# A change to a kernel

A Trainium2 kernel in Tile for eight cores. Each change is traced through the code before it is run; then its result is given, and at the end why.

## The inputs

From the reference program:

~~~python
D_MODEL = 1024
BATCH = 1
SEQ = 2048
DEPTH = 1
CHUNK = 64
GMLP_BLOCK = 128
SB_QBLOCK = 128
MIX_WIDTH = D_MODEL
WIDTH_A = MIX_WIDTH // 2
WIDTH_B = MIX_WIDTH - WIDTH_A
HEAD_DIM = 64
HEADS_A = WIDTH_A // HEAD_DIM
HEADS_B = WIDTH_B // HEAD_DIM
IN_WIDTH = 3 * WIDTH_A + 4 * WIDTH_B
DEEPNORM_ALPHA = (2 * DEPTH) ** 0.25
DEEPNORM_BETA = (8 * DEPTH) ** -0.25
LN_EPS = 1e-5
kernel_name = "hybrid_gmlp_stickbreaking_deepnorm_adaln"
_first_inputs = setup_float32
_narrow_inputs = setup_float32
_drawn_inputs = setup_float32
def setup_float32(seed: int = 0) -> dict:
    key = jax.random.key(0)
    ks = jax.random.split(key, 12)
    f32 = jnp.float32
    x = jax.random.normal(ks[0], (BATCH, SEQ, D_MODEL), f32)
    c = jax.random.normal(ks[1], (BATCH, D_MODEL), f32)
    w_ada = jax.random.normal(ks[2], (DEPTH, D_MODEL, 3 * D_MODEL), f32) * (0.1 * D_MODEL ** -0.5)
    b_ada = jax.random.normal(ks[3], (DEPTH, 3 * D_MODEL), f32) * 0.02
    w_in = jax.random.normal(ks[4], (DEPTH, D_MODEL, IN_WIDTH), f32) * D_MODEL ** -0.5
    ln_v_g = 1.0 + 0.02 * jax.random.normal(ks[5], (DEPTH, WIDTH_A), f32)
    ln_v_b = 0.02 * jax.random.normal(ks[6], (DEPTH, WIDTH_A), f32)
    w_spatial = jax.random.normal(ks[7], (DEPTH, HEADS_A, GMLP_BLOCK, GMLP_BLOCK), f32) * GMLP_BLOCK ** -0.5
    b_spatial = 1.0 + 0.02 * jax.random.normal(ks[8], (DEPTH, HEADS_A, GMLP_BLOCK), f32)
    w_out = jax.random.normal(ks[9], (DEPTH, MIX_WIDTH, D_MODEL), f32) * (MIX_WIDTH ** -0.5 * DEEPNORM_BETA)
    ln_g = 1.0 + 0.02 * jax.random.normal(ks[10], (DEPTH, D_MODEL), f32)
    ln_b = 0.02 * jax.random.normal(ks[11], (DEPTH, D_MODEL), f32)
    return {"x": x, "c": c, "w_ada": w_ada, "b_ada": b_ada, "w_in": w_in,
            "ln_v_g": ln_v_g, "ln_v_b": ln_v_b, "w_spatial": w_spatial, "b_spatial": b_spatial,
            "w_out": w_out, "ln_g": ln_g, "ln_b": ln_b}
def setup_float32(seed=0):
    import zlib
    import numpy as np
    out = dict(_first_inputs(seed))
    spreads = {}
    factors = {'b_ada': 4.771,
     'ln_v_g': 8.0,
     'ln_v_b': 8.0,
     'b_spatial': 8.0,
     'ln_g': 2.923,
     'ln_b': 2.83}
    for name, (base, spread) in spreads.items():
        noise = np.random.default_rng([zlib.crc32(name.encode()), seed]).standard_normal(out[name].shape)
        drawn = base * np.exp(spread * noise) if base else spread * noise
        out[name] = __import__('jax').numpy.asarray(drawn.astype(out[name].dtype))
    for name, factor in factors.items():
        out[name] = (out[name] * factor).astype(out[name].dtype)
    return out
def setup_float32(seed=0):
    out = dict(_narrow_inputs(seed))
    wider = {'ln_v_g': 6.09, 'ln_v_b': 5.61, 'b_spatial': 5.46, 'ln_g': 3.28, 'ln_b': 3.29}
    for name, times in wider.items():
        mean = out[name].mean()
        out[name] = (mean + times * (out[name] - mean)).astype(out[name].dtype)
    return out
def setup_float32(seed=0):
    import zlib
    import numpy as np
    out = dict(_drawn_inputs(seed))
    spreads = {}
    factors = {}
    for name, (base, spread) in spreads.items():
        noise = np.random.default_rng([zlib.crc32(name.encode()), seed]).standard_normal(out[name].shape)
        drawn = base * np.exp(spread * noise) if base else spread * noise
        out[name] = __import__('jax').numpy.asarray(drawn.astype(out[name].dtype))
    for name, factor in factors.items():
        out[name] = (out[name] * factor).astype(out[name].dtype)
    return out
def setup_inputs():
    return {k: jnp.asarray(v).astype(jnp.bfloat16) for k, v in setup_float32(0).items()}
~~~

## The kernel

This version passes the check below.

~~~python
import concourse.bass as bass
import concourse.tile as tile
from concourse import mybir
from concourse.libnrt import PhysicalAddress
from concourse.replica_groups import get_dma_mask_from_physical, logical_to_physical_core_id
BF = mybir.dt.bfloat16
F32 = mybir.dt.float32
I32 = mybir.dt.int32
AF = mybir.ActivationFunctionType
OP = mybir.AluOpType
AX = mybir.AxisListType
ET = mybir.EngineType
CHUNKS = [(0, 512), (512, 512), (1024, 512), (1536, 256), (1792, 256)]
EXCH = [
    (0, 1024, 1, 2, None),
    (1024, 512, 2, 1, None),
    (1536, 256, 3, 1, 0),
    (1792, 256, 4, 1, 32),
]
GROUPS = [list(range(8))]
ALPHA = 2.0 ** 0.25
ALPHA_HI = 1.1875
EPS = 1e-5
def input_shard_spec():
    ax = ("core_a", "core_b", "hbm")
    return {
        "w_ada": (None, None, ax),
        "b_ada": (None, ax),
        "ln_v_g": (None, ax),
        "ln_v_b": (None, ax),
        "w_spatial": (None, ax, None, None),
        "b_spatial": (None, ax, None),
    }
def to_rank0(tc, cc, sem, dst, src, acquire=None, count=1):
    for arm in tc.SwitchCoreId([ET.Pool]):
        me = arm.logical % 8
        phys = [logical_to_physical_core_id(arm.logical - me + r, arm.node_id_4) for r in range(8)]
        masks = [get_dma_mask_from_physical(p, phys[0]) for p in phys]
        pa = PhysicalAddress.from_phys(phys[0], node_id=arm.node_id_4)
        cc.remote_dma(dst[:, me, :], src, remote_sem=sem, pid=pa.pnc, routing_id=pa.rid, dma_engine_mask=masks[me])
        if me == 0 and acquire is not None:
            cc.wait_inc(sem, count * sum(m.bit_count() for m in masks), acquire=acquire)
def kernel(tc: tile.TileContext, ins: dict, outs: list) -> None:
    nc = tc.nc
    with (
        tc.sbuf_pool(name="const", bufs=1) as cp,
        tc.sbuf_pool(name="work", bufs=3) as wp,
        tc.psum_pool(name="ps", bufs=1) as pp,
        tc.manual_schedule(engines={ET.PE, ET.Activation, ET.DVE, ET.SP, ET.Pool}),
    ):
        body(tc, nc, ins, outs, cp, wp, pp)
def body(tc, nc, ins, outs, cp, wp, pp):
    out = outs[0]
    mm = nc.tensor.matmul
    dve = nc.vector
    act = nc.scalar
    x = ins["x"][0]
    w_in = ins["w_in"][0]
    w_out = ins["w_out"][0]
    early = tc.sbuf_pool(name="early", bufs=1)
    ep = early.__enter__()
    crow = cp.tile([8, 128], BF, name="crow")
    bada = cp.tile([3, 128], BF, name="bada")
    wada = ep.tile([128, 8, 384], BF, name="wada")
    nc.scalar.dma_start(out=crow[:], in_=ins["c"][0].rearrange("(k p) -> k p", p=128))
    nc.scalar.dma_start(out=bada[:], in_=ins["b_ada"][0].rearrange("(j p) -> j p", p=128))
    nc.sync.dma_start(out=wada[:], in_=ins["w_ada"][0].rearrange("(k p) n -> p k n", p=128))
    wt = ep.tile([128, 8, 448], BF, name="wt")
    w_in_v = w_in.rearrange("(k p) n -> p k n", p=128)
    def load_w(i, sec):
        return nc.sync.dma_start(out=wt[:, :, i * 64 : (i + 1) * 64], in_=w_in_v[:, :, bass.ds(pid * 64 + sec * 512, 64)])
    pid = nc.partition_id()
    xown = ep.tile([128, 4, 512], BF, name="xown")
    x_v = x.rearrange("(c t p) d -> p c t d", c=4, t=4)
    for c, n in ((0, 1), (1, 3)):
        nc.sync.dma_start(
            out=xown[:, c : c + n, :],
            in_=x_v[:, c : c + n, bass.ds(pid // 2, 1), bass.ds((pid % 2) * 512, 512)].rearrange("p c t d -> p (c t) d"),
        )
    load_w(0, 3)
    load_w(1, 4)
    ones = cp.tile([128, 128], BF, name="ones")
    dve.memset(ones[:], 1.0)
    ident = cp.tile([128, 128], BF, name="ident")
    nc.gpsimd.memset(ident[:], 0.0)
    nc.gpsimd.affine_select(out=ident[:], in_=ident[:], pattern=[[-1, 128]], compare_op=OP.not_equal,
                            fill=1.0, base=0, channel_multiplier=1)
    modall = cp.tile([128, 8, 3], F32, name="modall")
    xT = cp.tile([128, 4, 8, 512], BF, name="xT")
    ccx_ = tc.collective(replica_groups=GROUPS, shared_outs=[modall[:], xT[:]], sems=5)
    ccx = ccx_.__enter__()
    cs = cp.tile([128, 16, 32], BF, name="cs")
    nc.gpsimd.memset(cs[:], 1.0)
    nc.gpsimd.affine_select(out=cs[:], in_=cs[:], pattern=[[1, 16], [-1, 32]], compare_op=OP.is_gt, fill=0.0, base=0, channel_multiplier=0)
    tri = cp.tile([128, 128], BF, name="tri")
    nc.gpsimd.memset(tri[:], -1.0)
    nc.gpsimd.affine_select(out=tri[:], in_=tri[:], pattern=[[-1, 128]], compare_op=OP.is_ge,
                            fill=0.0, base=0, channel_multiplier=1)
    neg = cp.tile([128, 128], BF, name="neg")
    nc.gpsimd.memset(neg[:], 0.0)
    nc.gpsimd.affine_select(out=neg[:], in_=neg[:], pattern=[[1, 128]], compare_op=OP.is_gt,
                            fill=-1.0e30, base=0, channel_multiplier=-1)
    keep = cp.tile([128, 128], BF, name="keep")
    nc.gpsimd.memset(keep[:], 1.0)
    nc.gpsimd.affine_select(out=keep[:], in_=keep[:], pattern=[[1, 128]], compare_op=OP.is_gt,
                            fill=0.0, base=0, channel_multiplier=-1)
    kT = cp.tile([128, 2048], BF, name="kT")
    qT = cp.tile([128, 2048], BF, name="qT")
    kq2 = cp.tile([128, 2, 2048], BF, name="kq2")
    vv = cp.tile([128, 16, 64], BF, name="vv")
    mh = cp.tile([128, 16], F32, name="mh")
    dve.memset(mh[:], -0.5)
    eps16 = cp.tile([128, 1], F32, name="eps16")
    dve.memset(eps16[:], EPS / 256.0)
    warm = cp.tile([1, 1], F32, name="warm")
    dve.memset(warm[:], 0.0)
    act.activation(warm[:], warm[:], AF.Softplus)
    warmp = pp.tile([128, 512], F32, name="warmp", tag="pc", bufs=1)
    ptc = pp.tile([128, 8], BF, name="ptc", tag="misc", bufs=1)
    nc.tensor.transpose(ptc[:], crow[:], ident[:8, :8])
    cT = cp.tile([128, 8], BF, name="cT")
    dve.tensor_copy(cT[:], ptc[:])
    pm = pp.tile([128, 3], F32, name="pm", tag="misc", bufs=1)
    modf = modall[:].rearrange("p r f -> p (r f)")
    def tr_pe(c):
        px = pp.tile([128, 4, 128], BF, name="px", tag="px", bufs=2)
        for k in range(4):
            nc.tensor.transpose(px[:, k, :], xown[:, c, k * 128 : (k + 1) * 128], ident[:])
        mine = ep.tile([128, 4, 128], BF, name=f"xmine{c}")
        return mine, dve.tensor_copy(mine[:], px[:])
    def tr_send(c, mine):
        inc = ccx.remote_dma_broadcast_einops(xT[:, c], mine[:].rearrange("p a b -> p (a b)"), remote_sem=ccx.sems[c],
                                              repeat="R p f -> S p R f")
        ccx.wait_inc(ccx.sems[c], inc, acquire=[xT[:, c]])
    def xcols(c, k):
        return xT[:, c, k // 4 : 8 : 2, (k % 4) * 128 : (k % 4) * 128 + 128]
    def xrows(t, k):
        return xT[:, t // 4, (t % 4) * 2 + k // 4, (k % 4) * 128 : (k % 4) * 128 + 128]
    modr = cp.tile([128, 3], F32, name="modr")
    for j in range(3):
        mm(pm[:, j : j + 1], bada[:], ident[:3, j : j + 1], start=True, stop=False)
        for k in range(8):
            mm(pm[:, j : j + 1], wada[:, k, j * 128 : (j + 1) * 128], cT[:, k : k + 1], start=False, stop=(k == 7))
    dve.tensor_copy(modr[:], pm[:])
    mine0, _ = tr_pe(0)
    inc = ccx.remote_dma_broadcast_einops(modall[:], modr[:], remote_sem=ccx.sems[4], repeat="R p f -> S p R f")
    ccx.wait_inc(ccx.sems[4], inc, acquire=[modall[:]])
    tr_send(0, mine0)
    for c in range(1, 4):
        mine, gate_inst = tr_pe(c)
        tr_send(c, mine)
    late_loads = [load_w(4, 0), load_w(5, 1), load_w(6, 5), load_w(2, 2), load_w(3, 6)]
    tc.add_manual_dep(late_loads[0].ins, gate_inst.ins.name,
                      mybir.DependencyInfo(mybir.DependencyClass.Sync, mybir.DependencyReason.DATA), reason="queue order")
    lnvg = cp.tile([128, 64], BF, name="lnvg")
    lnvb = cp.tile([128, 64], BF, name="lnvb")
    wsp = cp.tile([128, 128], BF, name="wsp")
    bsp = cp.tile([128, 1], BF, name="bsp")
    nc.sync.dma_start(out=lnvg[:], in_=ins["ln_v_g"][0].partition_broadcast(128))
    nc.sync.dma_start(out=lnvb[:], in_=ins["ln_v_b"][0].partition_broadcast(128))
    nc.sync.dma_start(out=wsp[:], in_=ins["w_spatial"][0, 0])
    nc.sync.dma_start(out=bsp[:], in_=ins["b_spatial"][0, 0].rearrange("(p o) -> p o", o=1))
    wo = cp.tile([128, 8, 1024], BF, name="wo")
    nc.sync.dma_start(out=wo[0:64], in_=w_out[0:512, :].rearrange("(h p) n -> p h n", p=64))
    nc.sync.dma_start(out=wo[64:128], in_=w_out[512:1024, :].rearrange("(h p) n -> p h n", p=64))
    xr = cp.tile([128, 1024], BF, name="xr")
    for e in (2, 3):
        q0, n, _, nsub, slots = EXCH[e]
        p0 = slots
        nc.sync.dma_start(out=xr[p0 : p0 + n // 8, :], in_=x[bass.ds(pid * (n // 8) + q0, n // 8), :])
    xres = {}
    for e, u in ((0, 0), (0, 1), (1, 0)):
        q0, n = EXCH[e][:2]
        t_ = xres[e, u] = cp.tile([128, 512], BF, name=f"xres{e}{u}")
        for g in range(2):
            nc.sync.dma_start(out=t_[g * 64 : (g + 1) * 64, :], in_=x[bass.ds(pid * (n // 8) + q0 + u * 64, 64), g * 512 : (g + 1) * 512])
    lns = {}
    for G in (2, 4):
        P, NW = 128 // G, 1024 // G
        for nm in ("ln_g", "ln_b"):
            dst = lns[nm, G] = cp.tile([128, NW], BF, name=f"{nm}{G}")
            for g in range(G):
                nc.sync.dma_start(out=dst[g * P : (g + 1) * P, :], in_=ins[nm][0, g * NW : (g + 1) * NW].partition_broadcast(P))
    ida = []
    pairs = {}
    bspf = cp.tile([128, 1], F32, name="bspf")
    def late_consts():
        nc.gpsimd.memset(wsp[0:64, 64:128], 0.0)
        nc.gpsimd.tensor_copy(bspf[:], bsp[:])
        for G in (2, 4):
            nc.gpsimd.tensor_scalar(lns["ln_g", G][:], lns["ln_g", G][:], 1.0 / 16.0, None, OP.mult)
        nc.gpsimd.memset(kT[64:128, :], 0.0)
        for b in (64, 96):
            v = kT[b : b + 16, :].rearrange("p (t f) -> p t f", f=128)
            nc.gpsimd.affine_select(out=v, in_=v, pattern=[[-1, 16], [0, 128]], compare_op=OP.not_equal,
                                    fill=-1.0, base=0, channel_multiplier=1)
        for i, val in enumerate((ALPHA_HI, ALPHA - ALPHA_HI)):
            a = cp.tile([128, 128], BF, name=f"ida{i}")
            nc.gpsimd.tensor_scalar(a[:], ident[:], val, None, OP.mult)
            ida.append(a)
        for key, G, val in ((2, 2, 0.5), (4, 4, 0.25), (0, 4, 1.0 / 1024)):
            pr = pairs[key] = cp.tile([128, 128], F32, name=f"pair{key}")
            nc.gpsimd.memset(pr[:], 0.0)
            for g in range(1 - G, G):
                nc.gpsimd.affine_select(out=pr[:], in_=pr[:], pattern=[[-1, 128]], compare_op=OP.not_equal,
                                        fill=val, base=g * (128 // G), channel_multiplier=1)
    for k in range(8):
        mm(warmp[:, 0:384], ones[:], wada[:, k, :], start=True, stop=True)
    shT = cp.tile([128, 8], BF, name="shT")
    sc1 = cp.tile([128, 8], F32, name="sc1")
    dve.tensor_scalar(sc1[:], modf[:, 8:16], 1.0, None, OP.add)
    dve.tensor_copy(shT[:], modf[:, 0:8])
    ws = cp.tile([128, 8, 448], BF, name="ws")
    def scale_w(lo, hi, eng):
        for k in range(8):
            eng.tensor_scalar(ws[:, k, lo:hi], wt[:, k, lo:hi], sc1[:, k : k + 1], None, OP.mult)
    scale_w(0, 128, dve)
    colb = cp.tile([128, 2], F32, name="colb")
    def col_bias(g, f):
        pb = pp.tile([128, 1], F32, name="pb", tag="misc", bufs=1)
        for k in range(8):
            mm(pb[:], wt[:, k, g * 128 : (g + 1) * 128], shT[:, k : k + 1], start=(k == 0), stop=(k == 7))
        dve.tensor_copy(colb[:, g : g + 1], pb[:])
    zs = cp.tile([128, 2048], BF, name="zs")
    ug = cp.tile([128, 16, 128], BF, name="ug")
    fill = []
    L = {}
    def add(cost, f):
        fill.append((cost, f))
    def unit_col(c, g):
        cols = slice(c * 512, (c + 1) * 512)
        p = [None]
        def step(k):
            def f():
                if k == 0:
                    p[0] = pp.tile([128, 512], F32, name="pcol", tag="pp", bufs=2)
                mm(p[0][:], ws[:, k, g * 128 : (g + 1) * 128], xcols(c, k), start=(k == 0), stop=(k == 7))
                if k == 7:
                    L["col", g, c] = True
                    if g == 0:
                        dve.tensor_scalar(qT[0:64, cols], p[0][0:64, :], colb[0:64, 0:1], 0.125, OP.add, OP.mult)
                        if c < 2:
                            act.activation(kT[0:64, cols], p[0][64:128, :], AF.Identity, bias=colb[64:128, 0:1])
                        else:
                            dve.tensor_scalar(kT[0:64, cols], p[0][64:128, :], colb[64:128, 0:1], None, OP.add)
                        dve.tensor_copy(kq2[64:128, 1, cols], qT[0:64, cols])
                        dve.tensor_copy(kq2[64:128, 0, cols], kT[0:64, cols])
                    else:
                        dve.tensor_scalar(zs[:, cols], p[0][:], colb[:, 1:2], 0.5, OP.add, OP.mult)
            return f
        for k in range(8):
            add(512, step(k))
    rowb = cp.tile([128, 192], F32, name="rowb")
    def unit_row(t):
        p = [None]
        def step(j, k):
            def f():
                if j == 0 and k == 0:
                    p[0] = pp.tile([128, 2, 192], F32, name="prow", tag="pp", bufs=2)
                mm(p[0][:, j, :], xrows(t + j, k), ws[:, k, 256:448], start=(k == 0), stop=(k == 7))
                if k == 7:
                    if j == 1:
                        rb = rowb[:].unsqueeze(1)
                        dve.tensor_tensor(ug[:, t : t + 2, :], p[0][:, :, 0:128], rb[:, :, 0:128].to_broadcast([128, 2, 128]), OP.add)
                        dve.tensor_tensor(vv[:, t : t + 2, :], p[0][:, :, 128:192], rb[:, :, 128:192].to_broadcast([128, 2, 64]), OP.add)
            return f
        for j in range(2):
            for k in range(8):
                add(192, step(j, k))
    shB = ep.tile([128, 8, 128], BF, name="shB")
    def bias_rows():
        pbr = pp.tile([128, 192], F32, name="pbr", tag="pc", bufs=1)
        for k in range(8):
            mm(pbr[:], shB[:, k, :], wt[:, k, 256:448], start=(k == 0), stop=(k == 7))
        dve.tensor_copy(rowb[:], pbr[:])
    def bias_z():
        col_bias(1, None)
    lp = [None]
    def gate_diag():
        dg = L["dg"] = ep.tile([128, 8, 128], BF, name="dg")
        for j in range(8):
            dve.tensor_scalar(dg[:, j, :], ident[:], modf[:, 16 + j : 17 + j], None, OP.mult)
    gb = L["gb"] = cp.tile([128, 1024], BF, name="gb")
    def gate_rows(n):
        pg = pp.tile([128, 512], F32, name="pg", tag="misc", bufs=1)
        mm(pg[:], ones[:], L["dg"][:, n * 4 : n * 4 + 4, :], start=True, stop=True)
        dve.tensor_scalar(gb[:, n * 512 : (n + 1) * 512], pg[:], 1.0, None, OP.add)
    def late_loads2():
        early.__exit__(None, None, None)
        late = tc.sbuf_pool(name="late", bufs=1, reuse_waits="tile")
        lp[0] = late.__enter__()
        L["pool"] = late
        pass
    def scale_wo(i):
        h, s = i // 2, slice((i % 2) * 512, (i % 2) * 512 + 512)
        (nc.gpsimd if i in (1, 4) else dve).tensor_tensor(wo[:, h, s], wo[:, h, s], L["gb"][:, s], OP.mult)
    mixT = cp.tile([128, 2048], BF, name="mixT")
    def gmlp_a():
        l = lp[0]
        act.activation(ug[:, :, 64:128], ug[:, :, 64:128], AF.Gelu_apprx_tanh)
        act.activation(ug[:, :, 0:64], ug[:, :, 0:64], AF.Gelu_apprx_tanh)
    def gmlp_stats():
        l = lp[0]
        va = ug[:, :, 64:128]
        st = l.tile([128, 2, 16], F32, name="st")
        sqf = l.tile([128, 16, 64], F32, name="sqf")
        dve.tensor_reduce(st[:, 0, :], va, AX.X, OP.add)
        dve.tensor_tensor(sqf[:], va, va, OP.mult)
        dve.tensor_reduce(st[:, 1, :], sqf[:], AX.X, OP.add)
        stall = l.tile([128, 8, 32], F32, name="stall")
        with tc.collective(replica_groups=GROUPS, shared_outs=[stall[:]], sems=1) as cc:
            inc = cc.remote_dma_broadcast_einops(stall[:], st[:].rearrange("p a b -> p (a b)"), remote_sem=cc.sems[0],
                                                 repeat="R p f -> S p R f")
            cc.wait_inc(cc.sems[0], inc, acquire=[stall[:]])
        L["wspT"] = l.tile([128, 128], BF, name="wspT")
        L["pgate"] = l.tile([128, 16, 64], BF, name="pgate")
        L["stall"] = stall
    def gmlp_b():
        l = lp[0]
        stall = L["stall"]
        va = ug[:, :, 64:128]
        gp = nc.gpsimd
        h4 = l.tile([128, 4, 32], F32, name="h4")
        h2 = l.tile([128, 2, 32], F32, name="h2")
        tot = l.tile([128, 32], F32, name="tot")
        gp.tensor_tensor(h4[:], stall[:, 0:4, :], stall[:, 4:8, :], OP.add)
        gp.tensor_tensor(h2[:], h4[:, 0:2, :], h4[:, 2:4, :], OP.add)
        gp.tensor_tensor(tot[:], h2[:, 0, :], h2[:, 1, :], OP.add)
        gp.tensor_scalar(tot[:], tot[:], 1.0 / 512.0, None, OP.mult)
        mu = tot[:, 0:16]
        var = l.tile([128, 16], F32, name="var")
        rstd = l.tile([128, 16], BF, name="rstd")
        gp.tensor_tensor(var[:], mu, mu, OP.mult)
        gp.tensor_tensor(var[:], tot[:, 16:32], var[:], OP.subtract)
        gp.tensor_scalar(var[:], var[:], 0.0, EPS, OP.max, OP.add)
        gp.tensor_tensor(rstd[:], var[:], mh[:], OP.pow)
        L["vst"] = (mu, rstd)
        L["vh"] = l.tile([128, 16, 64], BF, name="vh")
        L["vhb"] = l.tile([128, 16, 64], BF, name="vhb")
    def gmlp_v(step):
        vh, vhb = L["vh"], L["vhb"]
        mu, rstd = L["vst"]
        B3 = [128, 16, 64]
        if step == 0:
            dve.tensor_tensor(vh[:], ug[:, :, 64:128], mu.unsqueeze(2).to_broadcast(B3), OP.subtract)
        elif step == 1:
            dve.tensor_tensor(vhb[:], vh[:], rstd[:].unsqueeze(2).to_broadcast(B3), OP.mult)
        elif step == 2:
            dve.tensor_tensor(vhb[:], vhb[:], lnvg[:].unsqueeze(1).to_broadcast(B3), OP.mult)
        else:
            dve.tensor_tensor(vhb[:], vhb[:], lnvb[:].unsqueeze(1).to_broadcast(B3), OP.add)
    def gmlp_w():
        pw = pp.tile([128, 128], BF, name="pw", tag="px", bufs=2)
        nc.tensor.transpose(pw[:], wsp[:], ident[:])
        dve.tensor_copy(L["wspT"][:], pw[:])
    def gmlp_mix(h):
        pg_ = L["pgate"]
        pmx = pp.tile([128, 8, 64], F32, name="pmx", tag="px", bufs=2)
        mm(pmx[:], L["wspT"][:], L["vhb"][:, h * 8 : (h + 1) * 8, :], start=True, stop=True)
        dve.scalar_tensor_tensor(pg_[:, h * 8 : (h + 1) * 8, :], pmx[:], bspf[:], ug[:, h * 8 : (h + 1) * 8, 0:64],
                                 OP.add, OP.mult)
    def gmlp_t(h):
        pg_ = L["pgate"]
        pt = pp.tile([64, 8, 128], BF, name="pt", tag="px", bufs=2)
        for j in range(8):
            nc.tensor.transpose(pt[:, j, :], pg_[:, h * 8 + j, :], ident[:])
        cols = slice(h * 1024, (h + 1) * 1024)
        dve.tensor_tensor(mixT[0:64, cols], pt[:].rearrange("p a b -> p (a b)"), zs[0:64, cols], OP.mult)
    def silu(c):
        cols = slice(c * 512, (c + 1) * 512)
        th = wp.tile([128, 512], F32, name="th", bufs=4)
        act.activation(th[:], zs[:, cols], AF.Tanh)
        if c < 2:
            dve.scalar_tensor_tensor(zs[:, cols], th[:], 1.0, zs[:, cols], OP.add, OP.mult)
        else:
            nc.gpsimd.tensor_tensor(th[:], th[:], zs[:, cols], OP.mult)
            nc.gpsimd.tensor_tensor(zs[:, cols], th[:], zs[:, cols], OP.add)
    col_bias(0, None)
    unit_col(0, 0)
    for _, f in fill:
        f()
    fill.clear()
    gate_diag()
    add(0, lambda: ccx_.__exit__(None, None, None))
    unit_col(1, 0)
    add(0, lambda: dve.tensor_copy(shB[:], shT[:].unsqueeze(2).to_broadcast([128, 8, 128])))
    unit_col(2, 0)
    add(0, lambda: scale_w(256, 448, dve))
    unit_col(3, 0)
    add(1536, bias_rows)
    unit_row(0)
    unit_row(2)
    unit_row(4)
    add(0, lambda: scale_w(128, 256, nc.gpsimd))
    add(512, lambda: gate_rows(0))
    unit_row(6)
    add(512, lambda: gate_rows(1))
    add(0, late_consts)
    unit_row(8)
    add(0, bias_z)
    for t in range(10, 16, 2):
        unit_row(t)
    add(0, late_loads2)
    add(-5000, gmlp_a)
    unit_col(0, 1)
    add(0, gmlp_stats)
    for c in (1, 2):
        unit_col(c, 1)
    add(0, gmlp_b)
    unit_col(3, 1)
    total = sum(c for c, _ in fill)
    sps = {}
    pcs = {}
    def colsum_mm(batch):
        for c, t in batch:
            d = max(0, t - 4 * c)
            if t == 4 * c:
                pcs[c] = pp.tile([128, 128], F32, name="pc", tag=("pc", "misc")[c % 2], bufs=1)
            for g in range(d, 4):
                mm(pcs[c][32 * g : 32 * g + 32, :], cs[:, t, :], sps[c, t][:, (g - d) * 128 : (g - d + 1) * 128], start=(t == 4 * c),
                   stop=(t == (g if c == 0 else 4 * c - 1)))
    def colsum_out(c):
        if True:
            pc = pcs[c]
            hi = wp.tile([128, 128], BF, name="hi", bufs=2)
            lo = wp.tile([128, 128], BF, name="lo", bufs=2)
            dve.tensor_copy(hi[:], pc[:])
            dve.tensor_tensor(lo[:], pc[:], hi[:], OP.subtract)
            for g in range(4):
                cols = slice(c * 512 + g * 128, c * 512 + g * 128 + 128)
                dve.tensor_copy(qT[64:96, cols], hi[32 * g : 32 * g + 32, :])
                dve.tensor_copy(qT[96:128, cols], lo[32 * g : 32 * g + 32, :])
    def order(c):
        return [*range(4 * c, 4 * c + 4), *range(0, 4 * c)]
    batches = [[(c, t) for t in order(c)[b : b + 4]] for c in range(4) for b in range(0, 4 * c + 4, 4)]
    done = 0.0
    nwo = 0
    for i, batch in enumerate(batches):
        c = batch[0][0]
        if batch[0][1] == 4 * c:
            slack = 1500
            while ("col", 0, c) not in L or slack > 0:
                slack -= 0 if ("col", 0, c) not in L else fill[0][0]
                cost, f = fill.pop(0)
                f()
                done += cost
        pzs = []
        for j, (c, t) in enumerate(batch):
            off = max(0, t - 4 * c) * 128
            pz = pp.tile([128, 512], F32, name="pzA", tag=("px", "pz")[j % 2], bufs=2)
            if j % 2 == 0:
                kk, qq = kT[0:64, :], qT[0:64, :]
            else:
                kk, qq = kq2[64:128, 0, :], kq2[64:128, 1, :]
            mm(pz[:, off:], kk[:, t * 128 : (t + 1) * 128], qq[:, c * 512 + off : (c + 1) * 512], start=True, stop=True)
            pzs.append(pz)
        for (c, t), pz in zip(batch, pzs):
            off = max(0, t - 4 * c) * 128
            sp = cp.tile([128, 512 - off], BF, name=f"sp_{c}_{t}")
            sps[c, t] = sp
            act.activation(sp[:], pz[:, off:], AF.Softplus)
            if t >= 4 * c:
                dve.tensor_tensor(sp[:, 0:128], sp[:, 0:128], keep[:], OP.mult)
        for b in {1: (0,), 3: (1, 2), 5: (3, 4), 7: (5, 6), 9: (7, 8)}.get(i, ()):
            colsum_mm(batches[b])
        for b in {1: (0,), 3: (2,), 7: (5,)}.get(i, ()):
            colsum_out(batches[b][0][0])
        goal = total * (i + 1) / len(batches)
        while fill and done < goal:
            cost, f = fill.pop(0)
            f()
            done += cost
        if i >= 5:
            for _ in range(3):
                if nwo < 16:
                    scale_wo(nwo)
                    nwo += 1
    for _, f in fill:
        f()
    while nwo < 16:
        scale_wo(nwo)
        nwo += 1
    gmlp_w()
    colsum_mm(batches[-1])
    colsum_out(3)
    recvs, ys, ydst = [], [], []
    base = 0
    xTf = xT[:].rearrange("p a b c -> p (a b c)")
    for e, ex in enumerate(EXCH):
        recvs.append(lp[0].tile([128, 8, ex[1] // 8], BF, name=f"recv{e}"))
    for e, ex in enumerate(EXCH):
        NW = ex[1]
        ys.append(lp[0].tile([128, NW], BF, name=f"y{e}"))
        ydst.append(xTf[:, base : base + 8 * NW].rearrange("p (r n) -> p r n", r=8))
        base += 8 * NW
    y3dst = [lp[0].tile([64, 8, 256], BF, name=f"y3dst{i}") for i in range(2)]
    cc_ = tc.collective(replica_groups=GROUPS, shared_outs=[*(r[:] for r in recvs), *ydst[0:3], *(d[:] for d in y3dst)], sems=8)
    cc = cc_.__enter__()
    zlo = lp[0].tile([64, 2048], BF, name="zlo")
    def zcopy(k):
        q0, n = CHUNKS[k]
        (dve if k < 2 else nc.gpsimd).tensor_copy(zlo[:, q0 : q0 + n // 2], zs[64:128, q0 : q0 + n // 2])
    def a2a(e):
        q0, n = EXCH[e][:2]
        src = mixT[:, q0 : q0 + n].rearrange("p (s f) -> p s f", s=8)
        inc = cc.remote_dma_broadcast_einops(recvs[e][:], src, remote_sem=cc.sems[e], rearrange="R p S f -> S p R f")
        cc.wait_inc(cc.sems[e], inc, acquire=[recvs[e][:]])
    def av(k, t, w, off):
        q0, n = CHUNKS[k]
        h = n // 2
        last = t == order_k(k)[-1]
        if t * 128 == q0:
            L["po", k] = pp.tile([128, 256], F32, name="po", tag=("pc", "misc")[k % 2], bufs=1)
        po = L["po", k]
        for g in range(2):
            o = max(off - g * h, 0)
            if o < h:
                mm(po[64 * g : 64 * g + 64, o:h], vv[:, t, :], w[:, g * h + o : g * h + h], start=(t * 128 == q0),
                   stop=(t == 1 + 2 * g if k == 0 else last))
        if last:
            c0, c1 = slice(q0, q0 + h), slice(q0 + h, q0 + n)
            dve.tensor_tensor(mixT[64:128, c0], po[0:64, 0:h], zlo[:, c0], OP.mult)
            L["evac", k] = dve.tensor_tensor(mixT[64:128, c1], po[64:128, 0:h], zs[64:128, c1], OP.mult)
            for e, ex in enumerate(EXCH):
                if ex[2] == k and e > 0:
                    a2a(e)
    pys = {}
    def dims(e):
        sb = EXCH[e][1] // 8 // EXCH[e][3]
        G = 128 // sb
        return sb, G, 1024 // G
    def halves(e, u):
        NW = dims(e)[2]
        if e == 3:
            return [(pys[e, 0], 0, NW // 2), (pys[e, 1], NW // 2, NW // 2)]
        return [(pys[e, u], 0, NW)]
    def residual(e):
        sb, G, NW = dims(e)
        p0 = EXCH[e][4]
        pys[e, 0] = pp.tile([128, 512], F32, name="py", tag="px", bufs=2)
        if e == 3:
            pys[e, 1] = pp.tile([128, 512], F32, name="py", tag="misc", bufs=1)
        for py, c0, w in halves(e, 0):
            for i in range(2):
                for g in range(G):
                    mm(py[g * sb : (g + 1) * sb, 0:w], ida[i][0:64, p0 : p0 + sb], xr[0:64, g * NW + c0 : g * NW + c0 + w], start=(i == 0), stop=False)
    def outproj_mm(e, u=0):
        sb, G, NW = dims(e)
        if e < 2:
            pys[e, u] = pp.tile([128, 512], F32, name="py", tag="px", bufs=2)
        for py, c0, w in halves(e, u):
            for h in range(8):
                for g in range(G):
                    mm(py[g * sb : (g + 1) * sb, 0:w], recvs[e][:, h, u * sb : (u + 1) * sb], wo[:, h, g * NW + c0 : g * NW + c0 + w],
                       start=(e < 2 and h == 0), stop=(h == 7))
    def stats(e, u=0):
        sb, G, NW = dims(e)
        l = lp[0]
        if e == 3:
            for i, (py, c0, w) in enumerate(halves(e, 0)):
                mv = L["mv", e, i] = l.tile([128, 2], F32, name=f"mv{e}{i}")
                sq = l.tile([128, w], F32, name=f"sq{i}")
                act.activation(sq[:], py[:, 0:w], AF.Square, accum_out=mv[:, 1:2])
                dve.tensor_reduce(mv[:, 0:1], py[:, 0:w], AX.X, OP.add)
            return
        mv = L["mv", e, u] = l.tile([128, 2], F32, name=f"mv{e}{u}")
        bst = l.tile([128, 6], F32, name=f"bst{e}{u}")
        py = pys[e, u]
        if e < 2:
            py = l.tile([128, 512], F32, name=f"res{e}{u}")
            dve.scalar_tensor_tensor(py[:], xres[e, u][:], ALPHA, pys[e, u][:], OP.mult, OP.add)
            pys[e, u] = py
        dve.bn_stats(bst[:], py[:, 0:NW])
        dve.bn_aggr(mv[:], bst[:])
        dve.scalar_tensor_tensor(mv[:, 1:2], mv[:, 0:1], mv[:, 0:1], mv[:, 1:2], OP.mult, OP.add)
    def outproj(e, u=0):
        outproj_mm(e, u)
        stats(e, u)
    def norm(e, u=0):
        sb, G, NW = dims(e)
        l = lp[0]
        nm = f"{e}{u}"
        ps = pp.tile([128, 2], F32, name="pst", tag="pz", bufs=2)
        if e == 3:
            for i in range(2):
                mm(ps[:], pairs[0][:], L["mv", e, i][:], start=(i == 0), stop=(i == 1))
        else:
            mm(ps[:], pairs[G][:], L["mv", e, u][:], start=True, stop=True)
        if e < 2:
            me = l.tile([128, 2], F32, name=f"me{nm}")
            dve.tensor_copy(me[:], ps[:])
        else:
            me = ps
        t1 = l.tile([128, NW], F32, name=f"t1{nm}")
        v = l.tile([128, 1], F32, name=f"v{nm}")
        mu, ex2 = me[:, 0:1], me[:, 1:2]
        y = ys[e][:, u * NW : (u + 1) * NW]
        if e >= 2:
            dve.tensor_scalar(v[:], mu, mu, ex2, OP.mult, OP.subtract)
            dve.tensor_scalar(v[:], v[:], -1.0, 0.0, OP.mult, OP.max)
            act.activation(v[:], v[:], AF.Sqrt, bias=eps16[:], scale=1.0 / 256.0)
            for py, c0, w in halves(e, u):
                dve.scalar_tensor_tensor(t1[:, c0 : c0 + w], py[:, 0:w], mu, lns["ln_g", G][:, c0 : c0 + w], OP.subtract, OP.mult)
            dve.reciprocal(v[:], v[:])
            dve.scalar_tensor_tensor(y, t1[:], v[:], lns["ln_b", G][:], OP.mult, OP.add)
            return
        gp = nc.gpsimd
        rs = l.tile([128, 1], F32, name=f"rs{nm}")
        gp.tensor_tensor(v[:], mu, mu, OP.mult)
        gp.tensor_tensor(v[:], ex2, v[:], OP.subtract)
        gp.tensor_scalar(v[:], v[:], 0.0, EPS, OP.max, OP.add)
        gp.tensor_scalar(v[:], v[:], 1.0 / 256.0, None, OP.mult)
        gp.tensor_tensor(rs[:], v[:], mh[:, 0:1], OP.pow)
        dve.scalar_tensor_tensor(t1[:], pys[e, u][:, 0:NW], mu, lns["ln_g", G][:], OP.subtract, OP.mult)
        dve.scalar_tensor_tensor(y, t1[:], rs[:], lns["ln_b", G][:], OP.mult, OP.add)
    def send(e, u=0):
        sb, G, NW = dims(e)
        cols = slice(u * NW, (u + 1) * NW)
        if e < 2:
            to_rank0(tc, cc, cc.sems[4], ydst[e][:, :, cols], ys[e][:, cols], [ydst[0], ydst[1]] if e == 1 else None, 3)
        elif e == 2:
            to_rank0(tc, cc, cc.sems[5], ydst[e], ys[e][:], [ydst[e]])
        else:
            for i in range(2):
                to_rank0(tc, cc, cc.sems[6 + i], y3dst[i][:], ys[e][i * 64 : (i + 1) * 64, :], [y3dst[i][:]])
    def store(e, after=None):
        q0, n, _, nsub, _ = EXCH[e]
        sb, G, NW = dims(e)
        rows = out[0, q0 : q0 + n, :].rearrange("(r u p) n -> u p r n", r=8, u=nsub)
        with tc.If(pid == 0):
            for u in range(nsub):
                for g in range(G):
                    src = y3dst[g // 2][g % 2 * 32 : g % 2 * 32 + 32] if e == 3 else ydst[e][g * sb : (g + 1) * sb, :, u * NW : (u + 1) * NW]
                    st = nc.sync.dma_start(out=rows[u, :, :, g * NW : (g + 1) * NW], in_=src)
                    if after is not None:
                        tc.add_manual_dep(st.ins, after.ins.name, mybir.DependencyInfo(mybir.DependencyClass.Sync,
                                          mybir.DependencyReason.DATA), reason="queue order")
                        after = None
    def order_k(k):
        q0, n = CHUNKS[k]
        d = q0 // 128
        return [*range(d, d + n // 128), *range(0, d)]
    bl = [(k, t) for k in range(len(CHUNKS)) for t in order_k(k)]
    events = {0: [lambda: silu(0), lambda: zcopy(0), lambda: gmlp_v(0)], 1: [lambda: silu(1), lambda: zcopy(1)], 2: [lambda: gmlp_v(1)],
              3: [lambda: gmlp_v(2)], 4: [lambda: gmlp_v(3)], 5: [lambda: silu(2)], 6: [lambda: silu(3), *(lambda k=k: zcopy(k) for k in range(2, 5))],
              12: [lambda: gmlp_mix(0)], 13: [lambda: gmlp_mix(1)],
              16: [lambda: gmlp_t(0), lambda: a2a(0)], 17: [lambda: gmlp_t(1)],
              19: [lambda: outproj(0, 0), lambda: outproj(0, 1)],
              20: [lambda: norm(0, 0), lambda: send(0, 0)], 22: [lambda: norm(0, 1)], 27: [lambda: send(0, 1)],
              36: [lambda: outproj(1)], 41: [lambda: norm(1), lambda: send(1)], 43: [lambda: store(0)],
              49: [lambda: residual(2), lambda: residual(3)]}
    avs = {7: 4, 14: 11, 22: 19, 26: 23, 33: 30, 40: 37, 47: 44, 53: 53}
    pend = []
    for i, (k, t) in enumerate(bl):
        q0, n = CHUNKS[k]
        c, cc0 = q0 // 512, q0 % 512
        off = max(0, t * 128 - q0)
        offc = max(0, t - 4 * c) * 128
        diag = t * 128 >= q0
        pz = pp.tile([128, 512], F32, name="pzB", tag=("pz", "pp")[i % 2], bufs=2)
        mm(pz[:, off:n], kT[:, t * 128 : (t + 1) * 128], qT[:, q0 + off : q0 + n], start=True, stop=False)
        mm(pz[:, off:n], tri[:], sps[c, t][:, cc0 + off - offc : cc0 + n - offc], start=False, stop=not diag)
        if diag:
            mm(pz[:, off : off + 128], ident[:], neg[:], start=False, stop=True)
        w = wp.tile([128, 512], BF, name="w", bufs=12)
        act.activation(w[:, off:n], pz[:, off:n], AF.Exp)
        pend.append((k, t, w, off))
        if i == len(bl) - 1:
            act.activation(warm[:], warm[:], AF.Sqrt)
        if i == len(bl) - 1:
            outproj_mm(2)
        while i in avs and len(pend) > i - avs[i]:
            av(*pend.pop(0))
        for e in events.get(i, ()):
            e()
    stats(2)
    norm(2)
    send(2)
    store(1, L["evac", 4])
    store(2)
    outproj(3)
    norm(3)
    send(3)
    store(3)
    cc_.__exit__(None, None, None)
    L["pool"].__exit__(None, None, None)
~~~

## The check

Each version is built for the chip and then run in the instruction-level simulator with its race detector on. The run must end, and the outputs must be finite and agree with the reference within bounds. A version can fail by a data race, a semaphore race, a deadlock, NaN or inf, wrong values, a read of memory that it has not written, or a refusal by the build. The simulator fills memory that was never written with NaN and refuses most reads of bytes that still belong to an earlier tile. Tile gives a tile its slot at its first write; tiles of one tag take their slots in the order in which the code first writes them, while other ready work may be reordered; a deadlock over slots is found when the kernel is built. The race detector takes semaphore waits and drains, with what follows from them, as order. Queue order serves between TensorE's matmuls and transposes, except in the row-tile case below; on another engine it does not order a compute instruction's write after an earlier compute instruction's read, whatever the distance. It also counts as data races, when nothing orders them, two engines on one PSUM bank and 32-partition quadrant, reads included; two matmuls from different row tiles of one tiling mode into one bank and quadrant; and two Pool instructions in which different Q7 cores both read or both write the same 16 partitions, the cores being counted from each operand's start partition. A wait on an engine's compute instruction covers its earlier compute instructions. Most reads of SBUF or PSUM bytes last written under another tensor's name are refused, padding included.

## Change 1, to the kernel above

~~~diff
--- before.py
+++ after.py
@@ -612,17 +612,18 @@
         gp.tensor_scalar(v[:], v[:], 1.0 / 256.0, None, OP.mult)
         gp.tensor_tensor(rs[:], v[:], mh[:, 0:1], OP.pow)
         dve.scalar_tensor_tensor(t1[:], pys[e, u][:, 0:NW], mu, lns["ln_g", G][:], OP.subtract, OP.mult)
+        L["y", e, u] = (y, t1, rs, G)
+    def norm_y(e, u=0):
+        y, t1, rs, G = L["y", e, u]
         dve.scalar_tensor_tensor(y, t1[:], rs[:], lns["ln_b", G][:], OP.mult, OP.add)
     def send(e, u=0):
         sb, G, NW = dims(e)
         cols = slice(u * NW, (u + 1) * NW)
-        if e < 2:
-            to_rank0(tc, cc, cc.sems[4], ydst[e][:, :, cols], ys[e][:, cols], [ydst[0], ydst[1]] if e == 1 else None, 3)
-        elif e == 2:
-            to_rank0(tc, cc, cc.sems[5], ydst[e], ys[e][:], [ydst[e]])
+        if e < 3:
+            to_rank0(tc, cc, cc.sems[4 + e], ydst[e][:, :, cols], ys[e][:, cols], [ydst[e]] if u == EXCH[e][3] - 1 else None, EXCH[e][3])
         else:
             for i in range(2):
-                to_rank0(tc, cc, cc.sems[6 + i], y3dst[i][:], ys[e][i * 64 : (i + 1) * 64, :], [y3dst[i][:]])
+                to_rank0(tc, cc, cc.sems[(7, 4)[i]], y3dst[i][:], ys[e][i * 64 : (i + 1) * 64, :], [y3dst[i][:]])
     def store(e, after=None):
         q0, n, _, nsub, _ = EXCH[e]
         sb, G, NW = dims(e)
@@ -643,11 +644,12 @@
     bl = [(k, t) for k in range(len(CHUNKS)) for t in order_k(k)]
     events = {0: [lambda: silu(0), lambda: zcopy(0), lambda: gmlp_v(0)], 1: [lambda: silu(1), lambda: zcopy(1)], 2: [lambda: gmlp_v(1)],
               3: [lambda: gmlp_v(2)], 4: [lambda: gmlp_v(3)], 5: [lambda: silu(2)], 6: [lambda: silu(3), *(lambda k=k: zcopy(k) for k in range(2, 5))],
-              12: [lambda: gmlp_mix(0)], 13: [lambda: gmlp_mix(1)],
-              16: [lambda: gmlp_t(0), lambda: a2a(0)], 17: [lambda: gmlp_t(1)],
-              19: [lambda: outproj(0, 0), lambda: outproj(0, 1)],
-              20: [lambda: norm(0, 0), lambda: send(0, 0)], 22: [lambda: norm(0, 1)], 27: [lambda: send(0, 1)],
-              36: [lambda: outproj(1)], 41: [lambda: norm(1), lambda: send(1)], 43: [lambda: store(0)],
+              14: [lambda: gmlp_mix(0)], 15: [lambda: gmlp_mix(1)],
+              17: [lambda: gmlp_t(0), lambda: a2a(0)], 18: [lambda: gmlp_t(1)],
+              20: [lambda: outproj(0, 0)], 21: [lambda: outproj(0, 1)],
+              23: [lambda: norm(0, 0)], 24: [lambda: norm(0, 1), lambda: norm_y(0, 0), lambda: send(0, 0)],
+              25: [lambda: norm_y(0, 1)], 27: [lambda: send(0, 1)],
+              33: [lambda: outproj(1)], 36: [lambda: norm(1)], 38: [lambda: norm_y(1), lambda: send(1), lambda: store(0)],
               49: [lambda: residual(2), lambda: residual(3)]}
     avs = {7: 4, 14: 11, 22: 19, 26: 23, 33: 30, 40: 37, 47: 44, 53: 53}
     pend = []
~~~

### Trace

1. The hunks, in order.
 - `norm`: for e < 2 the last DVE instruction is cut out. The operands are stored in `L["y", e, u]`, and a new `norm_y` issues it.
 - `send`: e = 0, 1, 2 go through one branch on `cc.sems[4 + e]`. `ydst[e][:, :, cols]` is the destination, the acquire sits on the last u, and the count is `EXCH[e][3]`. For e = 3 the semaphores become 7 and 4.
 - `events`: `gmlp_mix`, `gmlp_t`, `a2a(0)` and `outproj(0, ·)` come later. `norm` and `norm_y` are spread over 23 to 25, `outproj(1)`, `norm(1)` and `send(1)` come earlier, and `store(0)` moves to 38. Tags touched are "px" (pmx, pt, py) and "pz" (pst).

2. `norm_y` operands. `norm(0, 0)` at 23 stores y, t1, rs and G = 2; `norm_y(0, 0)` at 24 reads them. `norm(0, 1)` at 24 is followed by `norm_y(0, 1)` at 25, and `norm(1)` at 36 by `norm_y(1)` at 38. Each tile has its own name (`t100`, `t101`, `rs00`, and so on) in a bufs=1 pool, so no slot is shared. For e >= 2 `norm` returns earlier and still writes y itself, and no `norm_y(2)` is called. The instruction is the same one: SBUF inputs and an SBUF output, all starting at partition 0.

3. Does every send follow its y? `send(0, 0)` is listed after `norm_y(0, 0)` at 24. `send(0, 1)` at 27 follows 25, and `send(1)` follows `norm_y(1)` within event 38. The DMA source is `ys[e][:, cols]`, written by DVE under that name. While `send(0, 0)` reads columns 0:512, `norm_y(0, 1)` writes 512:1024, which are disjoint bytes.

4. Shapes in `send`. For e = 0, sb = 1024/8/2 = 64, G = 2, NW = 512; cols are 0:512 and 512:1024 of a 1024-wide `ydst[0]`. For e = 1, sb = 64 and NW = 512, the whole width. For e = 2, sb = 32, G = 4, NW = 256, also the whole width. So `ydst[2][:, :, 0:256]` equals the old `ydst[2]`. Offsets in xT are 0, 8192, 12288 and 14336, ending at 16384 = 4·8·512.

5. Semaphore counts at rank 0. Let S be the sum of mask bits for one send from all eight cores. Sem 4 receives 2S from e = 0 and is waited with count 2 at u = 1. Sem 5 receives S from e = 1, sem 6 S from e = 2, and sem 7 S from `y3dst[0]`. Sem 4 then receives another S from `y3dst[1]`, waited with count 1. The a2a transfers keep sems 0 to 3, and `sems=8` covers index 7. The old three-send wait on sem 4 is gone together with its shared acquire: `ydst[0]` is acquired by the e = 0 wait and `ydst[1]` by the wait on sem 5.

6. Can an e = 3 increment of sem 4 meet the e = 0 wait? Suppose core s runs fast and core r's e = 0 data is late. Core r has no wait of its own for the landing of its e = 0 send, so r's Pool issue order proves nothing about landing. The order must come from rank 0. There `cc.wait_inc(sem, ...)` stands inside `tc.SwitchCoreId([ET.Pool])` under `me == 0`, so it is a Pool wait at event 27. Rank 0's Pool issues `a2a(2)` and `a2a(3)` afterwards. The trips: k = 0 has indices 0 to 3, k = 1 4 to 11, k = 2 12 to 23, k = 3 24 to 37, k = 4 38 to 53. `avs` pops through 23 at 26, through 37 at 40, through 44 at 47, and the rest at 53. So `a2a(3)` leaves rank 0 at 53, behind the wait of 27.

7. The rest of that chain. Core s issues `send(3)` only after `norm(3)`, which uses `outproj(3)`, which reads `recvs[3]`, acquired by a wait on sem 3 for all eight cores' increments, rank 0's among them. Hence every e = 3 increment of sem 4 follows rank 0's completed 2S wait. The Trainium skill's DMA page warns about two DMAs in flight sharing one semaphore; here the two uses are separated by that completed wait. Whether the builder counts the second wait as 3S or as S after a subtraction lies in unprinted code; either reading of `wait_inc` gives the same order.

8. Does the earlier Pool wait stall in a circle? Rank 0 at 27 waits for all cores' `send(0, 1)`. Those follow `a2a(0)` (17) and `a2a(1)` (26) on each core, and rank 0 issues both before its own wait. No core needs anything that rank 0 issues after 27 in order to reach its `send(0, 1)`. At 38, `send(1)` needs only `recvs[1]`, likewise already sent. The order is acyclic.

9. DVE and Pool around 23 to 25. DVE: `me00` copy, t100, `me01` copy, t101, then `norm_y(0, 0)`, which waits for `rs00`. Pool: v and rs for 00, then v and rs for 01, then send. Pool's second group needs `me01`, which DVE issues before its wait on `rs00`. Nothing points backwards.

10. Sources of `a2a(0)` at 17: `mixT` columns 0:1024. Rows 64:128 come from av of k = 0 and 1; at 14 the queue holds 10 and pops 7, indices 5 to 11, so k = 1 is finished. Rows 0:64 come from `gmlp_t(0)`, listed just before, with pgate from `gmlp_mix(0)` at 14. `a2a(1)` at 26 needs columns 1024:1536, covered by `gmlp_t(1)` at 18, after `gmlp_mix(1)` at 15.

11. Tag "px", two slots, in write order: pmx 14, pmx 15, pt 17, pt 18, py 20, py 21, py 33, residual at 49. Each is evacuated by DVE in its own event (`pgate`, `mixT`, or `res` in `stats`), so each predecessor two back is free without later PE work.

12. Tag "pz": pz 20, pz 22, pst 23, pz 24, pst 24, pz 26. The pst of 24 takes the slot of the pst of 23, freed after `me00`'s copy and the matmul's end. pz 26 waits for Exp 24. At 36, pz 36 precedes pst, which takes pz 34's slot. No release needs a later user. GpSimd reads `me` in SBUF, not `ps`, which respects the Trainium skill's PSUM rule that GpSimd cannot touch PSUM.

13. `store(0)` at 38 reads `ydst[0]`, acquired by the wait at 27. Remote writes to `ydst[1]` and `ydst[2]` go to other bytes of xT. `store(1)` at the end follows the wait on sem 5, and `store(2)` the wait on sem 6. In `store(3)`, `y3dst[1]` is acquired by the second sem 4 wait.

14. Weighing: values are unchanged, since the same instructions run on the same operands. The riskiest new access is the second use of `cc.sems[4]` by `y3dst[1]`. It is closed by the `wait_inc` of `send(0, 1)` on rank 0's Pool, which precedes the `a2a(3)` that every `send(3)` needs. What remains open is the builder's handling of a repeated wait on one semaphore. The forecast is a pass; if it fails, a semaphore race is the likeliest.

Verdict before the run: it passes the check (chance of passing: 82 in 100).

### Result

The version failed with a semaphore race.

~~~text
concourse.bass_interp.WorkerRaceCondition: Worker process crashed during simulation: 1 (exit code 1)
Worker 1 raised bass_rust.SemaphoreRace: core 0 (I-4687) increments semaphore 103:collective_2_88 from 208 to 224 and is ordered neither after SP (I-16181)'s wait for it >= 208 nor after core 0 (I-1427) (incremented it to 32), core 0 (I-1969) (incremented it to 48), core 3 (I-1430) (incremented it to 64), core 1 (I-1428) (incremented it to 80), core 7 (I-1424) (incremented it to 88), core 6 (I-1423) (incremented it to 96), core 5 (I-1426) (incremented it to 104), core 4 (I-1425) (incremented it to 112), core 3 (I-1973) (incremented it to 128), core 1 (I-1971) (incremented it to 144), core 7 (I [cut]
~~~

## Trying a fix

The message reports core 0's I-4687 raising semaphore 103 from 208 to 224, ordered neither after SP's wait for 208 nor after listed earlier increments; its end is cut. The semaphore is likely `cc.sems[4]`: the two e = 0 sends fill it, `store(0)` reads `ydst[0]` on SP, and the changed line `cc.sems[(7, 4)[i]]` adds `y3dst[1]`'s increments. I-1427 and I-1969 are then likely core 0's two e = 0 sends. Steps 6 and 7 rest on a Pool wait at 27, but `cc.wait_inc` executes nothing there: only the SP store waits, and neither `a2a(3)` nor `send(3)` follows it. A repair must keep e = 3 off sem 4. Both halves can share sem 7 under one count of 2, leaving `sems=8` unchanged. Sems 5 and 6 each serve one send per core.

~~~diff
--- before.py
+++ after.py
@@ -624,5 +624,5 @@
         else:
             for i in range(2):
-                to_rank0(tc, cc, cc.sems[(7, 4)[i]], y3dst[i][:], ys[e][i * 64 : (i + 1) * 64, :], [y3dst[i][:]])
+                to_rank0(tc, cc, cc.sems[7], y3dst[i][:], ys[e][i * 64 : (i + 1) * 64, :], [y3dst[0][:], y3dst[1][:]] if i == 1 else None, 2)
     def store(e, after=None):
         q0, n, _, nsub, _ = EXCH[e]
~~~

Sem 4 now receives only the two e = 0 sends, all counted by the wait that `store(0)` needs. Sem 7 receives both e = 3 halves; one count of 2 covers them, and both buffers are acquired before `store(3)`. This is the form already used for e = 0, with no new space or semaphore. The remaining risk is a second fault, hidden so far, in the moved events or the tail. A pass is likely. Chance of passing: 87 in 100.

The patched version passed the check.

The run confirms that moving `y3dst[1]` off slot 4 removes the reported race; the patched version was not run on a chip. The patch cures the fault, since slot 4 now receives only the e = 0 sends. It gives up the separate waits of the two e = 3 halves: in `store(3)` a read of `y3dst[0]` now waits for `y3dst[1]` too. A ninth slot for `y3dst[1]` would be another place to mend, untried. The sentence "A repair must keep e = 3 off sem 4" was too strong: with `block_collective=True` on the e = 0 wait, rank 0's Pool would run that wait before it issues `a2a(3)`, and every `send(3)` would then follow it (not run).

## Why change 1 failed

An increment that a wait for at least a count leaves out must be ordered after that wait or after the increments it counts. Otherwise it could stand in for a missing one. Before the change every send on slot 4 belonged to one announced total, and the e = 3 halves had slots 6 and 7.

On a chip no harm is shown by the printed code or the message, since the e = 0 sends are issued long before `send(3)`, so here only the checker objects (not run).

The trace in hindsight. Step 6 went wrong: "so it is a Pool wait at event 27". It took `cc.wait_inc` for an executed instruction because it stands in a Pool arm. The printed `acquire=acquire`, followed to the reader of `ydst[0]`, would have shown which engine waits: that reader is `nc.sync.dma_start` in `store(0)`.

`a2a(3)` touches `recvs[3]` and `mixT`, never `ydst[0]`, so no buffer ties it to that wait.

Step 7 built its chain on this, and "separated by that completed wait" is false. Step 13's "the wait at 27" is SP's wait before the store. Step 8's stall at 27 does not exist, though its conclusion of no circle stands. Step 14 named the right access and, as its second choice, the right kind of failure, but closed it with the same line. Step 5 had already counted the second use of slot 4 correctly.

Step 11's "Each is evacuated by DVE in its own event" is false for the two "px" tiles of `residual` at 49, which are read only in the tail. They are the last tiles of the tag, so no later tile waits for their slots.

To carry over. When a change gives one collective semaphore a second use, find the instruction that actually waits for the first count, through the later readers and writers of the `acquire=` buffers. Then check that every sender of the second use depends on that instruction, or on the increments it counts, since a `wait_inc` holds no engine by default.
